# A change to a kernel

A Trainium2 kernel in Tile. Each change is traced through the code before it is run; then its result is given, and at the end why.

## The reference

~~~python
import jax, jax.numpy as jnp
from jax import lax
import numpy as np
D_MODEL = 1024
BATCH = 1
SEQ = 1024
DEPTH = 1
DEC_BATCH = 1
DEC_SEQ = 32
PAST_LEN = 512
CHUNK = 64
C_CONV = D_MODEL // 2
CONV_WIDTH = 31
N_HEADS = 8
HEAD_DIM = 64
D_ATTN = N_HEADS * HEAD_DIM
D_FF = 4 * D_MODEL
Q_BLOCK = 128
LN_EPS = 1e-5
ATTN_SCALE = HEAD_DIM ** -0.5
NEG_INF = -1e30
DN_ALPHA = (2 * DEPTH) ** 0.25
DN_BETA = (8 * DEPTH) ** -0.25
OFF_GLU = 0
OFF_Q = OFF_GLU + 2 * C_CONV
OFF_K = OFF_Q + D_ATTN
OFF_V = OFF_K + D_ATTN
OFF_F = OFF_V + D_ATTN
OFF_G = OFF_F + N_HEADS
D_IN = OFF_G + 2 * D_MODEL
kernel_name = "conformer_conv_fox_gated_hybrid_step"
def _layer_norm(x, g, b):
    xf = x.astype(jnp.float32)
    mu = jnp.mean(xf, axis=-1, keepdims=True)
    var = jnp.mean(jnp.square(xf - mu), axis=-1, keepdims=True)
    y = (xf - mu) * lax.rsqrt(var + LN_EPS) * g.astype(jnp.float32) + b.astype(jnp.float32)
    return y.astype(x.dtype)
def _in_proj(x, w_in, b_f):
    bsz, t, _ = x.shape
    p = jnp.einsum('btd,de->bte', x, w_in)
    u = p[..., OFF_GLU:OFF_GLU + C_CONV] * jax.nn.sigmoid(p[..., OFF_GLU + C_CONV:OFF_Q])
    q = p[..., OFF_Q:OFF_K].reshape(bsz, t, N_HEADS, HEAD_DIM)
    k = p[..., OFF_K:OFF_V].reshape(bsz, t, N_HEADS, HEAD_DIM)
    v = p[..., OFF_V:OFF_F].reshape(bsz, t, N_HEADS, HEAD_DIM)
    logf = jax.nn.log_sigmoid(p[..., OFF_F:OFF_G].astype(jnp.float32) + b_f.astype(jnp.float32))
    g_conv = jax.nn.sigmoid(p[..., OFF_G:OFF_G + D_MODEL])
    g_attn = jax.nn.sigmoid(p[..., OFF_G + D_MODEL:D_IN])
    return u, q, k, v, logf, g_conv, g_attn
def _conv_branch(u_ext, w_dw, b_dw, ln_g, ln_b, w_out):
    y = lax.conv_general_dilated(
        u_ext, w_dw[:, None, :].astype(u_ext.dtype), window_strides=(1,), padding='VALID',
        dimension_numbers=('NWC', 'WIO', 'NWC'), feature_group_count=C_CONV)
    y = jax.nn.silu(_layer_norm(y + b_dw, ln_g, ln_b))
    return jnp.einsum('btc,cd->btd', y, w_out)
def _fox_attend(q, k, v, cq, ck, q_pos, k_pos):
    s = jnp.einsum('bqhd,bkhd->bhqk', q, k).astype(jnp.float32) * ATTN_SCALE
    bias = jnp.swapaxes(cq, 1, 2)[:, :, :, None] - jnp.swapaxes(ck, 1, 2)[:, :, None, :]
    mask = k_pos[None, :] <= q_pos[:, None]
    s = jnp.where(mask, s + bias, NEG_INF)
    p = jax.nn.softmax(s, axis=-1)
    return jnp.einsum('bhqk,bkhd->bqhd', p.astype(v.dtype), v)
def _fox_prompt(q, k, v, logf):
    bsz, t = q.shape[:2]
    c = jnp.cumsum(logf, axis=1)
    k_pos = jnp.arange(t)
    def block(i):
        start = i * Q_BLOCK
        qb = lax.dynamic_slice_in_dim(q, start, Q_BLOCK, axis=1)
        cb = lax.dynamic_slice_in_dim(c, start, Q_BLOCK, axis=1)
        return _fox_attend(qb, k, v, cb, c, start + jnp.arange(Q_BLOCK), k_pos)
    o = lax.map(block, jnp.arange(t // Q_BLOCK))
    return jnp.moveaxis(o, 0, 1).reshape(bsz, t, D_ATTN)
def _fox_sample(q, k, v, logf, cache_k, cache_v, cache_logf):
    bsz, t = q.shape[:2]
    past = cache_k.shape[1]
    k_all = jnp.concatenate([cache_k, k], axis=1)
    v_all = jnp.concatenate([cache_v, v], axis=1)
    c = jnp.cumsum(jnp.concatenate([cache_logf.astype(jnp.float32), logf], axis=1), axis=1)
    o = _fox_attend(q, k_all, v_all, c[:, past:], c, past + jnp.arange(t), jnp.arange(past + t))
    return o.reshape(bsz, t, D_ATTN)
def _tail(x, y_conv, o_attn, g_conv, g_attn, w_attn_out, w_o, ln1_g, ln1_b, w_up, w_down, ln2_g, ln2_b):
    y_attn = jnp.einsum('bte,ed->btd', o_attn, w_attn_out)
    mix = jnp.einsum('btd,de->bte', g_conv * y_conv + g_attn * y_attn, w_o)
    x1 = _layer_norm(DN_ALPHA * x + mix, ln1_g, ln1_b)
    h = jnp.square(jax.nn.relu(jnp.einsum('btd,df->btf', x1, w_up)))
    return _layer_norm(DN_ALPHA * x1 + jnp.einsum('btf,fd->btd', h, w_down), ln2_g, ln2_b)
def setup_inputs(seed: int = 0) -> dict:
    key = jax.random.key(seed)
    ks = jax.random.split(key, 24)
    f32 = jnp.float32
    def nrm(k, shape, scale):
        return jax.random.normal(k, shape, f32) * scale
    return {
        "x_prompt": nrm(ks[0], (BATCH, SEQ, D_MODEL), 1.0),
        "x_sample": nrm(ks[1], (DEC_BATCH, DEC_SEQ, D_MODEL), 1.0),
        "cache_conv": nrm(ks[2], (DEPTH, DEC_BATCH, CONV_WIDTH - 1, C_CONV), 0.5),
        "cache_k": nrm(ks[3], (DEPTH, DEC_BATCH, PAST_LEN, N_HEADS, HEAD_DIM), 1.0),
        "cache_v": nrm(ks[4], (DEPTH, DEC_BATCH, PAST_LEN, N_HEADS, HEAD_DIM), 1.0),
        "cache_logf": jax.nn.log_sigmoid(3.0 + nrm(ks[5], (DEPTH, DEC_BATCH, PAST_LEN, N_HEADS), 1.0)),
        "w_in": nrm(ks[6], (DEPTH, D_MODEL, D_IN), D_MODEL ** -0.5),
        "b_f": 3.0 + nrm(ks[7], (DEPTH, N_HEADS), 0.5),
        "w_dw": nrm(ks[8], (DEPTH, CONV_WIDTH, C_CONV), CONV_WIDTH ** -0.5),
        "b_dw": nrm(ks[9], (DEPTH, C_CONV), 0.02),
        "ln_conv_g": 1.0 + nrm(ks[10], (DEPTH, C_CONV), 0.02),
        "ln_conv_b": nrm(ks[11], (DEPTH, C_CONV), 0.02),
        "w_conv_out": nrm(ks[12], (DEPTH, C_CONV, D_MODEL), C_CONV ** -0.5),
        "w_attn_out": nrm(ks[13], (DEPTH, D_ATTN, D_MODEL), D_ATTN ** -0.5),
        "w_o": nrm(ks[14], (DEPTH, D_MODEL, D_MODEL), DN_BETA * D_MODEL ** -0.5),
        "ln1_g": 1.0 + nrm(ks[15], (DEPTH, D_MODEL), 0.02),
        "ln1_b": nrm(ks[16], (DEPTH, D_MODEL), 0.02),
        "w_up": nrm(ks[17], (DEPTH, D_MODEL, D_FF), D_MODEL ** -0.5),
        "w_down": nrm(ks[18], (DEPTH, D_FF, D_MODEL), DN_BETA * D_FF ** -0.5),
        "ln2_g": 1.0 + nrm(ks[19], (DEPTH, D_MODEL), 0.02),
        "ln2_b": nrm(ks[20], (DEPTH, D_MODEL), 0.02),
    }
def reference(x_prompt, x_sample, cache_conv, cache_k, cache_v, cache_logf,
              w_in, b_f, w_dw, b_dw, ln_conv_g, ln_conv_b, w_conv_out, w_attn_out, w_o,
              ln1_g, ln1_b, w_up, w_down, ln2_g, ln2_b):
    xp, xs = x_prompt, x_sample
    conv_p, k_p, v_p, lf_p = [], [], [], []
    conv_s, k_s, v_s, lf_s = [], [], [], []
    hist = CONV_WIDTH - 1
    for l in range(DEPTH):
        u, q, k, v, logf, gc, ga = _in_proj(xp, w_in[l], b_f[l])
        u_ext = jnp.pad(u, ((0, 0), (hist, 0), (0, 0)))
        y_conv = _conv_branch(u_ext, w_dw[l], b_dw[l], ln_conv_g[l], ln_conv_b[l], w_conv_out[l])
        o_attn = _fox_prompt(q, k, v, logf)
        xp = _tail(xp, y_conv, o_attn, gc, ga, w_attn_out[l], w_o[l],
                   ln1_g[l], ln1_b[l], w_up[l], w_down[l], ln2_g[l], ln2_b[l])
        conv_p.append(u_ext[:, -hist:])
        k_p.append(k)
        v_p.append(v)
        lf_p.append(logf)
        u, q, k, v, logf, gc, ga = _in_proj(xs, w_in[l], b_f[l])
        u_ext = jnp.concatenate([cache_conv[l].astype(u.dtype), u], axis=1)
        y_conv = _conv_branch(u_ext, w_dw[l], b_dw[l], ln_conv_g[l], ln_conv_b[l], w_conv_out[l])
        o_attn = _fox_sample(q, k, v, logf, cache_k[l], cache_v[l], cache_logf[l])
        xs = _tail(xs, y_conv, o_attn, gc, ga, w_attn_out[l], w_o[l],
                   ln1_g[l], ln1_b[l], w_up[l], w_down[l], ln2_g[l], ln2_b[l])
        conv_s.append(u_ext[:, -hist:])
        k_s.append(k)
        v_s.append(v)
        lf_s.append(logf)
    return (xp, xs,
            jnp.stack(conv_p), jnp.stack(k_p), jnp.stack(v_p), jnp.stack(lf_p),
            jnp.stack(conv_s), jnp.stack(k_s), jnp.stack(v_s), jnp.stack(lf_s))
_drawn_inputs = setup_inputs
def setup_inputs(seed=0):
    import zlib
    import numpy as np
    out = dict(_drawn_inputs(seed))
    spreads = {}
    factors = {'cache_logf': 54.624,
     'b_dw': 8.0,
     'ln_conv_g': 23.718,
     'ln_conv_b': 24.564,
     'ln1_g': 2.745,
     'ln1_b': 2.741,
     'ln2_g': 8.194,
     'ln2_b': 8.374,
     'cache_k': 3.655}
    for name, (base, spread) in spreads.items():
        noise = np.random.default_rng([zlib.crc32(name.encode()), seed]).standard_normal(out[name].shape)
        drawn = base * np.exp(spread * noise) if base else spread * noise
        out[name] = __import__('jax').numpy.asarray(drawn.astype(out[name].dtype))
    for name, factor in factors.items():
        out[name] = (out[name] * factor).astype(out[name].dtype)
    return out
~~~

## The kernel

This version passes the check below. Parts that the changes do not touch are left out, as marked.

~~~python
from itertools import chain
from contextlib import ExitStack, contextmanager
import numpy as np
import concourse.bass as bass
from concourse import mybir
from concourse._compat import with_exitstack
F32 = mybir.dt.float32
F32R = mybir.dt.float32r
BF16 = mybir.dt.bfloat16
AF = mybir.ActivationFunctionType
ALU = mybir.AluOpType
AX = mybir.AxisListType
PSUM = bass.MemoryType.PSUM
P = 128
D = 1024
SEQ = 1024
DEC = 32
T = SEQ + DEC
NCH = 3
CH = T // NCH
PAST = 512
NKS = PAST + DEC
# ... lines 23 to 25 left out
H = 8
DH = 64
D_FF = 4096
# ... lines 29 to 31 left out
KD = D // P
NJ = C_CONV // P
UE = HIST + SEQ + HIST + DEC
NC = SEQ + HIST + DEC
CC = NC // 3
NT = SEQ // P
FB = 4
NFB = D_FF // P // FB
RW = 1040
VW = 260
RB = 4
RAWB = 4
GA = 6
# ... lines 45 to 47 left out
YM = 2
# ... lines 49 to 52 left out
GB = 2
ROWS = range(NT)
MUS = "n2"
SBIAS = 0
VBIAS = 1000
RBIAS = 1000
KM = 3
PSUB = (0, 2)
# ... lines 61 to 72 stand in the diff
PRM = {}
NPRM = 0
for _name, _w in (("w_dw", NJ * WID), ("b_dw", NJ), ("lcg", NJ), ("lcb", NJ), ("l1g", KD),
                  ("l1b", KD), ("l2g", KD), ("l2b", KD), ("bf", H)):
    PRM[_name] = NPRM
    NPRM += _w
class Issue:
    def __init__(self, nc):
        self.nc = nc
        self.t = dict.fromkeys(("pe", "act", "dve", "pool", "dma"), 0.0)
        self.at, self.free, self.last = {}, {}, {}
        self.background = []
        self.filler, self.quota = [], 0.0
# ... lines 86 to 174 left out
    def dma(self, out, in_, queue=None):
        self.run("dma", max(450, Issue.size(out) * out.shape[0] * 4 / 360), [out], [in_])
        out, in_ = (t.bitcast(F32) if t.dtype == F32R else t for t in (out, in_))
        (queue or self.nc.sync).dma_start(out, in_)
# ... lines 179 to 181 left out
        self.nc.tensor.matmul(ps, lhsT=w, rhs=x, start=start, stop=stop)
# ... lines 183 to 185 left out
    def act(self, out, in_, func, bias=None, **kw):
        aps = [] if bias is None else [bias]
        self.run("act", self.size(in_) * 0.81 + (62 if self.psum(in_) else 103) + 93 * len(aps),
                 [out] + [v for k, v in kw.items() if k == "accum_out"], [in_] + aps)
        if bias is not None:
            kw["bias"] = bias
        self.nc.scalar.activation(out, in_, func, **kw)
# ... lines 193 to 195 left out
    def tt(self, out, a, b, op, eng="dve"):
        n = self.size(out)
        self.run(eng, n * 1.01 + 80 if eng == "dve" else n * 1.97 + 150, [out], [a, b])
        (self.nc.vector if eng == "dve" else self.nc.gpsimd).tensor_tensor(out, a, b, op)
# ... lines 200 to 211 left out
    def tile(self, shape, dtype, name, tag=None, bufs=1):
        if tag is None:
            return self.pool.tile(shape, dtype, name=name)
        t = self.pool.tile(shape, dtype, name=name, tag=tag, bufs=bufs)
        used = self.used.setdefault(tag, [])
        used.append(t.tensor.name)
        if len(used) > bufs:
            self.issue.free[used[-1]] = self.issue.last.get(used[-1 - bufs], 0.0) + 60
        return t
def col(t, k):
    return t[:, k * P:(k + 1) * P]
def f32(t):
    return t.bitcast(F32)
@with_exitstack
def hybrid_layer(ctx: ExitStack, tc, io):
    nc = tc.nc
    I = Issue(nc)
    dma, mm, act, cp, tt, ts, stt = I.dma, I.mm, I.act, I.cp, I.tt, I.ts, I.stt
    ADD, SUB, MUL, MAX, MIN = ALU.add, ALU.subtract, ALU.mult, ALU.max, ALU.min
# ... lines 231 to 237 left out
    chunks = [slice(c * CH, (c + 1) * CH) for c in range(NCH)]
    qk_s = {n: tc.dram_tile([H * DH, T], F32, name=f"{n}_s") for n in ("qh", "ql", "kh", "kl")}
    v_s = tc.dram_tile([H, P, NT, P], F32, name="v_s")
    vn_s = tc.dram_tile([H, DEC, P], F32, name="vn_s")
    c_s = tc.dram_tile([4, P, P], F32, name="c_s")
    g_s = tc.dram_tile([16, P, T], F32, name="g_s")
# ... lines 244 to 250 stand in the diff
    eps = const.tile([P, 1], F32, name="eps")
    nc.gpsimd.memset(eps, EPS)
    tiny = const.tile([P, 1], F32, name="tiny")
    act(tiny, eps, AF.Sigmoid)
    def par(name, j):
        return prm[:, PRM[name] + j:PRM[name] + j + 1]
    plan = [io["w_in"][m] for j in range(NJ) for m in (NJ + j, j)]
    plan += [io["w_v"][half, g] for half in range(2) for g in range(2)]
    plan += [io["w_in"][m + j] for j in range(4) for m in (8, 12)]
    plan += [io["w_in"][16 + m] for m in range(16)]
# ... lines 261 to 267 stand in the diff
    held = dict(raw=0, parts=0)
    kept = {NWO + m: lambda m=m: [row(7 + m + n, f"{x}_wo{m}") for n, x in enumerate(("whi", "wlo"))] for m in range(1, KD, 2)}
    class Weights:
        def __init__(self):
            self.raw, self.parts, self.taken, self.done, self.halves = [], [], 0, 0, 0
            self.engine, self.limit = "dve", NWO + 1
        def load(self):
            i = len(self.raw)
            held["raw"] += 1
            self.raw.append(ring.tile([P, RW // 2], F32, tag="raw", bufs=RAWB, name=f"raw{i}"))
            w = plan[i // 2]
            n = w.shape[1] // 2
            dma(self.raw[i][:, :n], w[:, i % 2 * n:(i % 2 + 1) * n])
        def split(self):
            i = self.halves
            self.halves += 1
            if i % 2 == 0:
                if i // 2 in kept:
                    self.parts.append(kept[i // 2]())
                else:
                    held["parts"] += 1
                    self.parts.append([ring.tile([P, RW], F32R, tag=x, bufs=RB, name=f"{x}{i // 2}") for x in ("whi", "wlo")])
            n = plan[i // 2].shape[1] // 2
            hi, lo = (t[:, i % 2 * n:(i % 2 + 1) * n] for t in self.parts[-1])
            raw = self.raw[i][:, :n]
# ... lines 293 to 303 left out
        def take(self):
            self.ahead()
            i = self.taken
            while self.halves < 2 * i + 2:
                if len(self.raw) == self.halves:
                    self.load()
                self.split()
            self.taken += 1
            return self.parts[i]
# ... lines 313 to 316 left out
    class Sums:
        def __init__(self, units):
            self.units, self.n, self.raw, self.sums, self.src, self.parts, self.pool = units, -5, {}, {}, {}, {}, None
        def load(self, u, i):
            if u < len(self.units):
                t = ring.tile([P, RW // 2], F32, tag="raw", bufs=RAWB, name=f"sraw{u}_{i}")[:, :512]
                dma(t, self.units[u][i])
                self.raw[u, i] = t
# ... lines 325 to 328 left out
        def step(self):
# ... lines 330 to 332 left out
            if u < len(self.units):
                raw = [self.raw.get((u, i)) for i in range(4)]
# ... lines 335 to 344 left out
                if (n + 5) % 2 == 0:
                    self.tiles = [ring.tile([P, RW], F32R, tag=x, bufs=RB, name=f"s{x}{n + 5}") for x in ("whi", "wlo")]
# ... lines 347 to 356 left out
    W = Weights()
# ... lines 358 to 360 left out
    I.always = W.ahead
    def mm3(ps, terms, late=False, low=False):
        order = [(0, i, j) for i in range(len(terms)) for j in range(3)]
        if late:
            order.sort(key=lambda o: o[2] == 2)
        if low:
            order.sort(key=lambda o: o[2] == 1)
        n = len(order)
        for s, (_, i, j) in enumerate(order):
            wh, wl, xh, xl = terms[i]
            mm(ps, wl if j == 2 else wh, xl if j == 1 else xh, s == 0, s == n - 1)
            if s % (8 if low else 6) == (7 if low else 5) and s < n - 1:
                yield False
        yield True
    def dense(ps, terms, late=False):
        for _ in mm3(ps, terms, late):
            I.service()
    xp = ctx.enter_context(pool("x"))
    def row(i, name, dtype=F32R):
        return xp.tile([P, T], dtype, tag=f"x{i}", bufs=1, name=name)
    xh = [row(k, f"xh{k}") for k in range(KD)]
# ... lines 382 to 388 stand in the diff
            parts = {}
            for c in range(NCH):
                if c not in parts:
                    two = range(c, NCH) if split and c == NCH - 2 else (c,)
                    for b in two:
                        ps = banks(f"g{m}_{b}")[:, :CH]
                        parts[b] = ps, mm3(ps, on_x(w, b), low=len(two) > 1)
                    if len(two) > 1:
                        for b in two:
                            for _ in range(2):
                                next(parts[b][1])
                                yield None
                        xh_read()
                ps, steps = parts[c]
                for last in steps:
                    if not last:
# ... lines 405 to 411 stand in the diff
    with pool("conv") as pv_, pool("a") as pa, pool("pa", space=PSUM) as psa:
        num = [0]
        def bank(name):
            num[0] += 1
            return psa.tile([P, 512], F32, tag="acc", bufs=8, name=f"ps_{name}_{num[0]}")
        def x_stream():
            raw = []
            def issue():
                i = len(raw)
                if i < 4 * NCH:
                    r = pa.tile([P, 2, CH], F32, tag="xr", bufs=XB, name=f"xr{i}")
                    dma(r, io["x"][2 * (i % 4):2 * (i % 4) + 2, :, chunks[i // 4]].rearrange("k p t -> p k t"))
                    raw.append(r)
            W.load()
            issue()
            W.load()
            for _ in range(XB - 1):
                issue()
                if len(raw) == 4:
                    W.load()
                    W.load()
            W.split()
# ... lines 434 to 449 left out
        ps = bank("warm")[:, :256]
        for _ in range(WARM):
# ... lines 452 to 500 left out
        def conv():
# ... lines 502 to 509 left out
            tiles = [[ca[j][:, cs] for j in range(NJ)] for cs in blocks]
# ... lines 511 to 520 left out
            for c in range(3):
# ... lines 522 to 524 left out
                sq = []
                for i, t in enumerate(tiles[c]):
                    tt(t, t, mu, SUB)
                    sq.append(pv_.tile([P, CC], F32, tag="lnsq", bufs=4, name=f"sq{i}_c{c}"))
# ... lines 529 to 619 left out
        for half in range(2):
            ws = [W.take() for g in range(2)]
            for t in range(9):
                tk = slice(t * P, (t + 1) * P) if t < 8 else slice(T - P, T)
                ps = bank("v")[:, :VW]
                terms = []
# ... lines 626 to 638 left out
                hs = slice(4 * half, 4 * half + 4)
# ... lines 640 to 648 left out
        for m in range(4):
            for name in "qk":
# ... lines 651 to 665 left out
                W.drop()
        for _ in gates(range(GA), bank, pa, "sig", 4):
            I.service()
        I.flush()
    yr = {t: [] for t in ("sh", "sl", "oh", "ol")}
    yw, yc, folded = [], [], []
    def load_o(k):
        for i, t in enumerate(("oh", "ol")):
            yr[t].append(row(8 + 3 * i + k, f"y{t}{k}"))
            dma(yr[t][k], o_s[i][k * P:(k + 1) * P, :])
    def y_terms(b, m, c):
        w = yw[m]
        return [(col(w[0], 4 * b + k), col(w[1], 4 * b + k), h[:, chunks[c]], l[:, chunks[c]])
                for k, (h, l) in enumerate(zip(yr["so"[b] + "h"], yr["so"[b] + "l"]))]
    W.engine = "pool"
    ctx_g = ExitStack()
    pg = ctx_g.enter_context(pool("g", side="right"))
    last_o = [pg.tile([P, T], F32R, name=f"yo{x}3") for x in "hl"]
    g_rows = {}
    def load_gates(m, where, bufs):
        g_rows[m] = [where.tile([P, T], F32, tag=f"gr{i}", bufs=bufs, name=f"yg{i}_{m}") for i in range(2)]
        for i in range(2):
# ... lines 688 to 757 stand in the diff
            def rows(name):
                return qk_s[name][hr, new].rearrange("(n p) t -> p n t", n=2)
            dma(heads(k1)[0:DH, :, PAST:], rows("kh"))
            dma(heads(k1)[DH:P, :, PAST:], rows("kh"))
            dma(heads(k2)[0:DH, :, PAST:], rows("kl"))
            dma(sqv[0][0:DH], rows("qh"))
            dma(sqv[0][DH:P], rows("ql"))
            dma(sqv[1][0:DH], rows("qh"))
            for n in range(2):
                dma(k2[DH:DH + 2, n * NKS:n * NKS + PAST].rearrange("s (t i) -> s t i", i=P), crows[0][2 * g + n, :, 8:12, :])
            dma(heads(k2)[DH:DH + 2, :, PAST:], crows[0][hs, :, 12, 0:DEC].rearrange("h s i -> s h i"))
            dma(sqv[1][DH + 2:DH + 4], crows[1][hs, :, 12, 0:DEC].rearrange("h s i -> s h i"))
            vv = v.rearrange("p (n t) e -> p n t e", n=2)
            dma(vv[0:DEC, :, 4, :], vn_s[hs].rearrange("h p e -> p h e"))
            raw = pb.tile([P, 2, PAST], F32, tag="ckr", bufs=1, name=f"ckr{g}")
            dma(raw, io["cache_k"][hs].rearrange("h p t -> p h t"))
            rv = pb.tile([P, 2, 4, DH], F32, tag="cvr", bufs=1, name=f"cvr{g}")
            dma(rv, io["cache_v"][hs].rearrange("h p t e -> p h t e"))
            def parts():
                kh = heads(k1)[:, :, 0:PAST]
                for n in range(2):
                    yield [raw]
                    cp(kh[:, n, :], raw[:, n, :])
                    tt(heads(k2)[0:DH, n, 0:PAST], raw[0:DH, n, :], f32(kh[0:DH, n, :]), SUB, "pool")
                for n in range(2):
                    yield [rv]
                    cp(vv[:, n, 0:4, 0:DH], rv[:, n])
# ... lines 785 to 796 stand in the diff
            if n < len(units):
                kind, h = units[n]
                loaded[n] = (load_head if kind == "prompt" else load_cached)(h, n)
        def softmax_a(ps, n, tag):
            mn = pb.tile([P, 1], F32, tag="mn", bufs=4, name=f"mn_{tag}")
            I.run("dve", n * 1.01 + 80, [mn], [ps])
            nc.vector.tensor_reduce(mn, ps, axis=AX.X, op=MIN)
            p = pb.tile([P, SEQ], F32, tag="p", bufs=3, name=f"p_{tag}")[:, :n]
            rs = pb.tile([P, 1], F32, tag="rs", bufs=4, name=f"rs_{tag}")
# ... lines 806 to 810 left out
        def fold(pv, n, tag, outs, parts=1, into=None):
            at = 0 if into is None else into[0]
            pr = slice(at, at + DH)
            a, b = (pb.tile([P, 256], F32, tag=x, bufs=1, name=f"{x}_{tag}")[pr, :parts * n] for x in ("oa", "ob"))
            act(a, pv[0:DH, :parts * n], AF.Copy)
            act(b, pv[DH:P, :parts * n], AF.Copy)
# ... lines 817 to 833 left out
        class Rows:
            def __init__(self, ops, h, r, pair):
                self.ops, self.h, self.r, self.pair, self.n = ops, h, r, pair, (r + 1) * P
            def scores(self):
                k1, k2, q1, q2, _ = self.ops
# ... lines 839 to 887 left out
        class Stream:
            def __init__(self, ops, g):
                self.ops, self.g = ops, g
            def scores(self):
                k1, k2, q1, q2, _ = self.ops
# ... lines 893 to 906 left out
            def turn(self):
# ... lines 908 to 911 left out
                for dst, k0, k1 in ((t[:, 0], 0, 4), (t[:, 1, 0:1], 4, 5)):
                    pt = psb.tile([P, 4, P], F32, tag="tr", bufs=2, name=f"ps_str{g}_{k0}")
                    I.fill(p, pt)
                    for kt in range(k0, k1):
                        r = min(P, NKS - kt * P)
                        I.tr(pt[0:r, kt - k0, :], p[:, kt * P:kt * P + r], ident)
                    src = pt[0:r, 0:k1 - k0, 0:2 * DEC]
                    hi, lo = dst[0:r, :, 0:2 * DEC], dst[0:r, :, 2 * DEC:]
                    act(hi, src, AF.Copy)
                    self.rest.append((lo, src, f32(hi)))
            def values(self):
# ... lines 923 to 925 left out
                out = pv[:, 0:4 * DEC].rearrange("p (i n q) -> p n i q", i=2, n=2)
                for n in range(2):
                    for kt in range(5):
                        r = P if kt < 4 else DEC
                        x = self.t[kt].rearrange("p (i n q) -> p n i q", i=2, n=2)[0:r, n]
                        mm(out[:, n], v[0:r, 5 * n + kt, :], x, kt == 0, kt == 4)
# ... lines 932 to 938 stand in the diff
                    load(n + 1)
                    yield Stream(ops, h)
                    continue
                for i, r in enumerate(ROWS):
                    if i % 2 == 0:
                        pair = []
                    if i == 2:
                        load(n + 1)
# ... lines 947 to 949 left out
        I.quota = Q0
        for a0 in chain(work(), (None,) * 3):
            I.quota += ((16 - GA + YM / 2) * 12 - Q0) / (H * NT + H // 2)
# ... lines 953 to 974 left out
    cblocks = [slice(b * CB, (b + 1) * CB) for b in range(NB)]
    num = [0]
    bank_pool, ln_pool = [None], [None]
# ... lines 978 to 989 left out
    def tmp(tag, bufs, name):
        return ln_pool[0].tile([P, LNW], F32, tag=tag, bufs=bufs, name=name)
    def run_sum(cs, m, s, tag, eng="dve"):
# ... lines 993 to 1016 left out
    def norm_out(cs, tag, s, emit, need=()):
        turned.append(False)
        return norm_steps(cs, tag, s, emit, [s, *need], len(turned) - 1)
    def norm_steps(cs, tag, s, emit, need, nth):
        n = cs.stop - cs.start
        tiles = [a[:, cs] for a in acc]
# ... lines 1023 to 1028 left out
        total, sq = None, []
# ... lines 1030 to 1048 left out
    with pool("ps1", space=PSUM) as bank_pool[0]:
        yo = [cbank("yo", "mu", 2)[:, :CB]]
        with pool("y") as py:
# ... lines 1052 to 1070 left out
            for n, (m, b) in enumerate(order):
                if b == 0 and 0 < m < KD - 2:
                    load_gates(m + 2, py, 2)
                while first and len(ahead) < (5 if n < YM * NB else 1):
# ... lines 1075 to 1077 left out
                    ps = cbank("yc")[:, :CB]
                    dense(ps, y_part(0, fm, cblocks[fb]))
                    ahead.append(ps)
                ps = yo.pop() if yo else cbank("yo", "mu", 2)[:, :CB]
                dense(ps, y_part(1, m, cblocks[b]))
                prod = [g[:, cblocks[b]] for g in g_rows[m]]
                for g in prod:
                    act(g, g, AF.Sigmoid)
                tt(prod[0], yc[m][:, cblocks[b]] if m < YM else ahead.pop(0), prod[0], MUL)
                tt(prod[1], ps, prod[1], MUL)
                tt(prod[0], prod[0], prod[1], ADD)
                if merged:
                    split(*merged.pop())
                merged.append((prod[0], m, b))
                if b == NB - 1:
                    W.drop()
            split(*merged.pop())
        ctx_g.close()
        acc = [row(m, f"acc{m}", F32) for m in range(KD)]
        xt = {}
        W.limit, W.engine = NPLAN, "dve"
# ... lines 1099 to 1107 stand in the diff
                if i < len(xorder):
                    m, b = xorder[i]
                    xrs.append(tmp("xr", 3, f"xr2_{i}"))
                    dma(xrs[-1], io["x"][m, :, cblocks[b]])
            tl, th = {}, {}
            step_b = const.tile([P, 4], F32, name="step_b")
            tt(step_b, prm[:, PRM["l1b"] + 4:PRM["l1b"] + 8], prm[:, PRM["l1b"]:PRM["l1b"] + 4], SUB)
            def combine():
                for n, i in enumerate((2, 1, 3, 4)):
                    tl[i] = [row(8 + 2 * n + k, f"tl{i}_{k}") for k in range(2)]
                t1, t2 = slice(0, 2 * CB), slice(2 * CB, T)
                late = []
                def second():
                    while late:
                        i, k, t, hi = late.pop(0)
                        tt(tl[i][k // 2][:, k % 2 * 2 * CB:(k % 2 + 1) * 2 * CB], t, f32(hi), SUB)
                def put(i, k, t, m, cs):
                    if m not in th:
                        th[m] = row(m, f"th{m}")
                    act(th[m][:, cs], t, AF.Copy)
# ... lines 1128 to 1152 left out
            for group in GROUPS:
                sums = {}
                for m in range(KD):
                    again = m in wk
                    w = wk[m] if again else W.take()
                    for b in group:
                        load_x(taken + 2)
                        taken += 1
                        ps = cbank("o")[:, :CB]
                        dense(ps, [(col(w[0], k), col(w[1], k), *mt[b].both(k)) for k in range(KD)])
                        stt(acc[m][:, cblocks[b]], xrs.pop(0), ALPHA, ps, MUL, ADD)
# ... lines 1164 to 1170 stand in the diff
                    xt[b] = xc
                    def emit(m, rstd, tiles, xc=xc, b=b):
                        stt(tiles[m], tiles[m], par("l1g", m), rstd, MUL, MUL)
                        for m in range(max(m - 1, 0), m if m < KD - 1 else KD):
                            t = tiles[m]
                            hi, lo = xc.both(m)
                            act(hi, t, AF.Identity, bias=par("l1b", m))
# ... lines 1178 to 1189 stand in the diff
                        second_half()
            halves = []
            def second_half():
                sp, r, f, b = halves.pop(0)
                tt(sp[:, 1, :], r, f32(sp[:, 0, :]), SUB)
                dma(hp_s[f][:, :, cblocks[b]], sp)
            order = [(f, b) for b in ORDER for f in range(4)] + [(f, b) for f in range(4, 2 * NPL) for b in ORDER]
            sums = combine()
            for n, (f, b) in enumerate(order):
                if len(ws) == f:
                    ws.append(W.take())
                I.finish(x1_norm[b])
                if n >= len(order) - NB:
                    for i in ((0, 1, 2, 3), (), (), ())[n - len(order)]:
                        S.load(0, i)
                    for _ in range((0, 1, 2, 2)[n - len(order)]):
# ... lines 1206 to 1223 stand in the diff
            for _ in sums:
                pass
            while pending:
                rest()
            second_half()
            I.flush()
    def grid(ap):
# ... lines 1231 to 1234 left out
    def product(name, terms):
        ps = pair_bank(name)
        for s, half in enumerate(terms):
            out = ps[:, s, :CB]
            for n, (wh, wl, h, l) in enumerate(half):
                mm(out, wh, h, n == 0, False)
                mm(out, wh, l, False, False)
                mm(out, wl, h, False, n == len(half) - 1)
        return ps[:, :, :CB]
    def x_op(i):
        def get(s, k):
            t1, t2 = cblocks[s], cblocks[2 + s]
            if i in (0, 1, 5):
                return xt[s if i < 2 else 2 + s].both(k if i == 0 else k + 4)
# ... lines 1249 to 1255 stand in the diff
        kind, *at = places[i]
        if kind == "quad":
            return [quad(at[0], x, at[1], f"{name}_").rearrange("p k t -> p (k t)") for x in "hl"]
        if kind == "row":
            return [row(14 + n, f"{name}_{n}") for n in range(2)]
        where = pw if at[0] < 2 else pd
        return [where.tile([P, T], F32R, tag=f"own{at[0]}{n}", bufs=1, name=f"{name}_{n}") for n in range(2)]
    def load_h():
        n = len(loaded)
        if n < 7 * NKB:
            u = unit(f"hu{n}", n % 12)
            for s in range(2):
# ... lines 1268 to 1276 stand in the diff
        def hidden(name):
            return ph.tile([P, 2, CB], F32, tag="r", bufs=8, name=name)
        def parts(r, dst, name, order):
            sp = []
            def first():
                sp.append(ph.tile([P, 2, 2, CB], F32R, tag="sp", bufs=4, name=name))
                act(sp[0].rearrange(order)[:, 0], r, AF.Copy)
            def second():
                hi, lo = (sp[0].rearrange(order)[:, i] for i in range(2))
                tt(lo, r, f32(hi), SUB)
                dma(dst, sp[0] if order.startswith("p s") else sp[0].rearrange("p h s x -> p h (s x)"))
            return first, second
        def operands(name, rs, dst):
            r11, r12, r21, r22 = rs
            t3 = []
            def less(a, b):
                return lambda: tt(a, a, b, SUB)
            def third():
                t3.append(ph.tile([P, 2, CB], F32, tag="t3", bufs=1, name=f"t3_{name}"))
                tt(t3[0], r22, r12, SUB)
# ... lines 1297 to 1320 left out
        for p in PAIRS:
# ... lines 1322 to 1341 left out
            rs, kb, fp = [r11, r12, r21, r22], p // 2 - (NFB - NKB), p % 2
# ... lines 1343 to 1358 left out
            t = pd.tile([P, 2 * CB], F32, tag="x1r", bufs=2, name=f"x1r{m}_{cs.start}")
# ... lines 1360 to 1390 left out
        extra, wd, pw = iter(()), [], None
        pair_bank("skip")
        for kb in range(NKB):
            if kb == 1:
                extra = residual()
            for g in range(2):
                end = kb == NKB - 1 and g == 1
                if end:
                    extra = chain(combined(0), combined(1))
                    x1s = {q: x1_half(2 * q + 1, half2) for q in range(2)}
                for i in range(7):
                    wh, wl = S.step()
                    next(extra, None)
                    if steps:
                        for f in steps.pop(0):
                            f()
                    elif pw is None:
# ... lines 1408 to 1410 left out
                        pd = ctx_d.enter_context(pool("d"))
                    u = loaded[7 * kb + i]
                    for n in range(2):
                        q = 2 * g + n
                        ps = product(f"d{i}", [[(col(wh, 2 * n + f), col(wl, 2 * n + f), u[s][:, 2 * f * CB:(2 * f + 1) * CB],
                                                 u[s][:, (2 * f + 1) * CB:(2 * f + 2) * CB]) for f in range(2)] for s in range(2)])
                        v = total(q, i).rearrange("p (s x) -> p s x", s=2)
                        if kb == 0:
                            act(v, ps, AF.Copy)
                        else:
# ... lines 1421 to 1428 stand in the diff
                        W.limit = NPLAN + (1, 1.5, 1.5, 2, 3, 4, 4)[i]
                        W.ahead()
        for _ in range(4):
            wd.append(W.take())
        for _ in extra:
            pass
        x1s.update({q: x1_half(2 * q + 1, half2) for q in (2, 3)})
        for _ in chain(combined(2), combined(3)):
            pass
# ... lines 1438 to 1440 left out
    ln_pool[0] = ctx.enter_context(pool("l2"))
    LNW, LNQ = max(TAIL), 3
    W.limit = len(plan)
    def output(cs, new=False):
        n = cs.stop - cs.start
        if new:
            out = [row(8 + k, f"out{k}", F32)[:, :2 * n].rearrange("p (k t) -> p k t", k=2) for k in range(4)]
        def emit(m, rstd, tiles):
            t = tiles[m]
# ... lines 1450 to 1469 left out
    def down_first(cs, tiles):
        ps = [cbank("dn")[:, :cs.stop - cs.start] for _ in range(tiles)]
        parts = [mm3(p, down_terms(m, cs)) for m, p in enumerate(ps)]
# ... lines 1473 to 1480 left out
    for i, cs in enumerate(tail):
# ... lines 1482 to 1498 left out
    tiles = [a[:, cs] for a in acc]
    nth, sq, var, s, held_ps = len(turned), [], None, None, {}
# ... lines 1501 to 1532 left out
    ps = cbank("var_last", "var", 1)[:, :n]
# ... lines 1534 to 1539 left out
    early, late = RDVE
# ... lines 1541 to 1553 left out
def _laid_out(inputs):
    a = {n: np.asarray(v) for n, v in inputs.items()}
    c = np.ascontiguousarray
    def tiles(w):
# ... lines 1558 to 1569 left out
    r["w_o"] = tiles(a["w_o"][0])
# ... lines 1571 to 1588 left out
def kernel(**inputs):
# ... lines 1590 to 1593 left out
    arrays, io = {}, {}
    for name, a in _laid_out(inputs).items():
        arrays[f"in_{name}_dram"] = a
        io[name] = nc.dram_tensor(f"in_{name}_dram", a.shape, F32, kind="ExternalInput").ap()
    for name, shape in _OUTS:
        io[name] = nc.dram_tensor(f"out_{name}_dram", shape, F32, kind="ExternalOutput").ap()
# ... lines 1600 to 1615 left out
~~~

## The check

Each version is built for the chip and then run in the instruction-level simulator with its race detector on. The run must end, and the outputs must be finite and agree with the reference within bounds. A version can fail by a data race, a semaphore race, a deadlock, NaN or inf, wrong values, a read of memory that it has not written, or a refusal by the build. The simulator fills memory that was never written with NaN and refuses most reads of bytes that still belong to an earlier tile. Tile gives a tile its slot at its first write; tiles of one tag take their slots in the order in which the code first writes them, while other ready work may be reordered; a deadlock over slots is found when the kernel is built.

## Change 1, to the kernel above

~~~diff
--- before.py
+++ after.py
@@ -61,12 +61,14 @@
 SPOOL = (4, 5)
 RSUB = (3, 4, 5, 6, 7)
 RDVE = ((0, 1), (2,))
-TAIL = (384, 384, 288)
+TAIL = (352, 352, 352)
 CB = T // 4
 NB = 4
 GROUPS = ((0, 2), (1,), (3,))
 ORDER = (0, 2, 1, 3)
 NPL = 3
+NLATE = 4
+WO_AGAIN = (0, 6)
 PAIRS = (*range(4, 15), 3, 15)
 NKB = 6
 NMARGIN = 2000.0
@@ -244,7 +246,7 @@
     s_s = [tc.dram_tile([NJ, P, T], F32, name=f"s{i}_s") for i in range(2)]
     x1_s = tc.dram_tile([KD, P, T], F32, name="x1_s")
     h_s = [[tc.dram_tile([P, 2, 2, 2, CB], F32, name=f"h{b}_{i}_s") for i in range(7)] for b in range(NKB)]
-    hp_s = [tc.dram_tile([P, 2, T], F32, name=f"hp{i}_s") for i in range(4 * (NFB - NKB))]
+    hp_s = [tc.dram_tile([P, T] if i < NLATE else [P, 2, T], F32, name=f"hp{i}_s") for i in range(4 * (NFB - NKB))]
     o_s = [tc.dram_tile([H * DH, T], F32, name=f"o{i}_s") for i in range(2)]
     ident = const.tile([P, P], F32, name="ident")
     prm = const.tile([P, NPRM], F32, name="prm")
@@ -261,7 +263,7 @@
     plan += [io["w_y"][m] for m in range(KD)]
     NWO = len(plan)
     plan += [io["w_o"][m] for m in range(KD)]
-    plan += [io["w_o"][m] for _ in range(2) for m in (0, 6)]
+    plan += [io["w_o"][m] for _ in range(2) for m in WO_AGAIN]
     plan += [io["w_up"][f] for f in range(2 * NPL)]
     NPLAN = len(plan)
     plan += [io["w_down"][fb, og] for og in range(4) for fb in range(NFB - NKB)]
@@ -382,7 +384,7 @@
     xl = [row(KD + k, f"xl{k}") for k in range(KD)]
     def on_x(w, c, rows=None):
         return [(col(w[0], k), col(w[1], k), xh[k][:, chunks[c]], xl[k][:, chunks[c]]) for k in range(KD)]
-    def gates(tiles, banks, staging, tag, bufs, xh_read=None, queue=None):
+    def gates(tiles, banks, staging, tag, bufs, xh_read=None):
         for m in tiles:
             w = W.take()
             split = xh_read is not None and m == tiles[-1]
@@ -405,7 +407,7 @@
                         yield None
                 g = staging.tile([P, CH], F32, tag=tag, bufs=bufs, name=f"gt{m}_{c}")
                 act(g, ps, AF.Copy)
-                dma(g_s[m, :, chunks[c]], g, queue)
+                dma(g_s[m, :, chunks[c]], g)
                 if c == NCH - 1:
                     W.drop()
                 yield None
@@ -688,70 +690,39 @@
             dma(g_rows[m][i], g_s[KD * i + m])
     with pool("b") as pb, pool("pb", space=PSUM) as psb:
         k2s, q2s = [], []
-        for i in range(2):
+        def constants(i):
             k2 = pb.tile([P, 2 * NKS], F32R, name=f"k2_{i}")
-            nc.vector.memset(f32(k2[DH:P, :]), 1.0)
+            nc.gpsimd.memset(f32(k2[DH:P, :]), 1.0)
             q2 = pb.tile([P, SEQ], F32R, name=f"q2_{i}")
             nc.gpsimd.memset(f32(q2[DH:P, :]), 0.0)
-            dma(q2[DH:DH + 2, :], k2[DH:DH + 2, 0:SEQ])
+            nc.gpsimd.memset(f32(q2[DH:DH + 2, :]), 1.0)
             k2s.append(k2)
             q2s.append(q2)
-        sq = [pb.tile([P, 2 * (P + DEC)], F32R, name=f"sq{i}") for i in range(2)]
-        sqv = [t.rearrange("p (n x) -> p n x", n=2)[:, :, 0:DEC] for t in sq]
-        sq1, sq2 = ([t[:, 0:P], t[:, P:2 * P]] for t in sq)
-        for t in sq:
-            nc.gpsimd.memset(f32(t), 0.0)
-        dma(sqv[1][DH:DH + 2], k2s[0][DH:DH + 2, 0:2 * DEC].rearrange("p (n x) -> p n x", n=2))
         crows = [c_s[2 * i:2 * i + 2].rearrange("s (t h) i -> h s t i", h=H) for i in range(2)]
         new = slice(SEQ, T)
         def bbank(name):
             return psb.tile([P, 512], F32, tag="acc", bufs=2, name="ps_" + name)
-        def load_s():
-            for i, t in enumerate(("sh", "sl")):
-                for k in range(4):
-                    yr[t].append(row(4 * i + k, f"y{t}{k}"))
-            for cs in chunks:
-                for k in range(4):
-                    for i, t in enumerate(("sh", "sl")):
-                        dma(yr[t][k][:, cs], s_s[i][k, :, cs])
-        def early():
-            for k in range(min(3, len(folded) // 2)):
-                load_o(k)
-            for m in range(YM):
-                yw.append(W.take())
-                yc.append(row(14 + m, f"yc{m}", F32))
-                for c in range(NCH):
-                    terms = y_terms(0, m, c)
-                    yield [t for t4 in terms for t in t4]
-                    ps = bbank(f"yc{m}_{c}")[:, :CH]
-                    for last in mm3(ps, terms):
-                        if not last:
-                            yield None
-                    act(yc[m][:, chunks[c]], ps, AF.Copy)
-                    yield None
-        I.filler.append([gates(range(GA, 16), bbank, pb, "g", GB, load_s, nc.scalar), None])
-        I.filler.append([early(), None])
         def load_head(h, i):
             hr = slice(h * DH, (h + 1) * DH)
-            k1 = pb.tile([P, 2 * NKS], F32R, tag="k1", bufs=2, name=f"k1_{h}")
-            q1 = pb.tile([P, SEQ], F32R, tag="q1", bufs=2, name=f"q1_{h}")
+            k1 = pb.tile([P, 2 * NKS], F32R, tag=f"k1{i % 2}", bufs=1, name=f"k1_{h}")
+            q1 = pb.tile([P, SEQ], F32R, tag=f"q1{h % 2}", bufs=1, name=f"q1_{h}")
             k2, q2 = k2s[i % 2], q2s[h % 2]
-            v = pb.tile([P, 10, P], F32R, tag="v", bufs=2, name=f"v_{h}")
-            dma(k1[0:DH, 0:SEQ], qk_s["kh"][hr, 0:SEQ])
-            dma(k1[DH:P, 0:SEQ], qk_s["kh"][hr, 0:SEQ])
-            queue = nc.scalar if h == 0 else None
+            v = pb.tile([P, 10, P], F32R, tag=f"v{i % 2}", bufs=1, name=f"v_{h}")
+            queue = nc.gpsimd if h == 0 else None
+            dma(k1[0:DH, 0:SEQ], qk_s["kh"][hr, 0:SEQ], queue)
+            dma(k1[DH:P, 0:SEQ], qk_s["kh"][hr, 0:SEQ], queue)
             dma(q1[0:DH], qk_s["qh"][hr, 0:SEQ], queue)
             dma(q1[DH:P], qk_s["ql"][hr, 0:SEQ], queue)
-            dma(k2[0:DH, 0:SEQ], qk_s["kl"][hr, 0:SEQ])
-            dma(k2[DH:DH + 2, 0:SEQ].rearrange("s (t i) -> s t i", i=P), crows[0][h, :, 0:NT, :])
+            dma(k2[0:DH, 0:SEQ], qk_s["kl"][hr, 0:SEQ], queue)
+            dma(k2[DH:DH + 2, 0:SEQ].rearrange("s (t i) -> s t i", i=P), crows[0][h, :, 0:NT, :], queue)
             dma(q2[0:DH], qk_s["qh"][hr, 0:SEQ], queue)
             dma(q2[DH + 2:DH + 4, :].rearrange("s (t i) -> s t i", i=P), crows[1][h, :, 0:NT, :], queue)
             dma(v[:, 0:NT, :], v_s[h])
             return k1, k2, q1, q2, v
         def load_cached(g, i):
-            k1 = pb.tile([P, 2 * NKS], F32R, tag="k1", bufs=2, name=f"sk1_{g}")
+            k1 = pb.tile([P, 2 * NKS], F32R, tag=f"k1{i % 2}", bufs=1, name=f"sk1_{g}")
             k2 = k2s[i % 2]
-            v = pb.tile([P, 10, P], F32R, tag="v", bufs=2, name=f"sv_{g}")
+            v = pb.tile([P, 10, P], F32R, tag=f"v{i % 2}", bufs=1, name=f"sv_{g}")
             hs, hr = slice(2 * g, 2 * g + 2), slice(2 * g * DH, 2 * (g + 1) * DH)
             def heads(t):
                 return t.rearrange("p (n x) -> p n x", n=2)
@@ -785,12 +756,46 @@
                     tt(vv[:, n, 0:4, DH:P], rv[:, n], f32(vv[:, n, 0:4, 0:DH]), SUB, "pool")
             I.add(parts(), "cached")
             return k1, k2, sq1, sq2, v
+        constants(0)
+        first_head = load_head(0, 0)
+        constants(1)
+        sq = [pb.tile([P, 2 * (P + DEC)], F32R, name=f"sq{i}") for i in range(2)]
+        sqv = [t.rearrange("p (n x) -> p n x", n=2)[:, :, 0:DEC] for t in sq]
+        sq1, sq2 = ([t[:, 0:P], t[:, P:2 * P]] for t in sq)
+        for t in sq:
+            nc.gpsimd.memset(f32(t), 0.0)
+        dma(sqv[1][DH:DH + 2], k2s[0][DH:DH + 2, 0:2 * DEC].rearrange("p (n x) -> p n x", n=2))
+        def load_s():
+            for i, t in enumerate(("sh", "sl")):
+                for k in range(4):
+                    yr[t].append(row(4 * i + k, f"y{t}{k}"))
+            for cs in chunks:
+                for k in range(4):
+                    for i, t in enumerate(("sh", "sl")):
+                        dma(yr[t][k][:, cs], s_s[i][k, :, cs])
+        def early():
+            for k in range(min(3, len(folded) // 2)):
+                load_o(k)
+            for m in range(YM):
+                yw.append(W.take())
+                yc.append(row(14 + m, f"yc{m}", F32))
+                for c in range(NCH):
+                    terms = y_terms(0, m, c)
+                    yield [t for t4 in terms for t in t4]
+                    ps = bbank(f"yc{m}_{c}")[:, :CH]
+                    for last in mm3(ps, terms):
+                        if not last:
+                            yield None
+                    act(yc[m][:, chunks[c]], ps, AF.Copy)
+                    yield None
+        I.filler.append([gates(range(GA, 16), bbank, pb, "g", GB, load_s), None])
+        I.filler.append([early(), None])
         units = []
         for h in range(H):
             units.append(("prompt", h))
             if 2 <= h < 6:
                 units.append(("cached", h - 2))
-        loaded = {}
+        loaded = {0: first_head}
         def load(n):
             if n == len(units) - 1:
                 load_gates(0, pg, 1)
@@ -932,7 +937,6 @@
                 fold(pv, 2 * DEC, f"s{g}", [(slice(n * DEC, (n + 1) * DEC),
                                              (slice((2 * g + n) * DH, (2 * g + n + 1) * DH), new)) for n in range(2)], 2)
         def work():
-            load(0)
             for n, (kind, h) in enumerate(units):
                 ops = loaded.pop(n)
                 if kind == "cached":
@@ -1099,9 +1103,8 @@
         S.pool = ctx_s.enter_context(pool("s", side="right"))
         with pool("l1") as ln_pool[0]:
             LNW, LNQ = CB, 2
-            for n in range(2):
-                kept[NWO + 2 + 2 * n] = lambda n=n: [ln_pool[0].tile([P, T], F32R, tag=f"d{n}", bufs=2, name=f"{x}_wo{2 + 2 * n}")
-                                                     for x in ("whi", "wlo")]
+            for n, m in enumerate(m for m in range(0, KD, 2) if m not in WO_AGAIN):
+                kept[NWO + m] = lambda n=n, m=m: [ln_pool[0].tile([P, T], F32R, tag=f"d{n}", bufs=2, name=f"{x}_wo{m}") for x in ("whi", "wlo")]
             xrs = []
             xorder = [(m, b) for g in GROUPS for m in range(KD) for b in g]
             def load_x(i):
@@ -1164,7 +1167,7 @@
                         sums[b] = run_sum(cblocks[b], m, sums.get(b), f"n1_{b}")
                     if not again:
                         W.drop()
-                    if m not in (0, 6):
+                    if m not in WO_AGAIN:
                         wk[m] = w
                 for b in group:
                     xc = Big(f"x1_{b}", b)
@@ -1178,12 +1181,12 @@
                             dma(x1_s[m, :, cblocks[b]], t)
                             stt(lo, t, par("l1b", m), f32(hi), ADD, SUB)
                     x1_norm[b] = (I.add(norm_out(cblocks[b], f"n1_{b}", sums[b], emit), f"n1_{b}"))
-            ws, pending, held_r = [], [], []
+            ws, pending = [], []
             def rest():
                 if pending:
                     r, f, b = pending.pop(0)
                     act(r, r, AF.Square)
-                    sp = ln_pool[0].tile([P, 2, CB], F32R, tag="spp", bufs=3, name=f"spp{f}_{b}")
+                    sp = ln_pool[0].tile([P, 2, CB], F32R, tag="spp", bufs=2, name=f"spp{f}_{b}")
                     act(sp[:, 0, :], r, AF.Copy)
                     halves.append((sp, r, f, b))
                     if len(halves) > 1:
@@ -1206,18 +1209,16 @@
                         S.step()
                 ps = cbank("up")[:, :CB]
                 dense(ps, [(col(ws[f][0], k), col(ws[f][1], k), *xt[b].both(k)) for k in range(KD)])
-                if n < 16:
-                    if n % 4 == 0:
-                        held_r.append(ln_pool[0].tile([P, T], F32, tag=f"d{n // 8}", bufs=2, name=f"r{n}"))
-                    r = held_r[-1][:, n % 4 * CB:(n % 4 + 1) * CB]
+                r = tmp("rp", 5, f"r{f}_{b}")
+                act(r, ps, AF.Relu)
+                if f < NLATE:
+                    dma(hp_s[f][:, cblocks[b]], r)
                 else:
-                    r = tmp("rp", 3, f"r{f}_{b}")
-                act(r, ps, AF.Relu)
-                pending.append((r, f, b))
+                    pending.append((r, f, b))
                 if n >= 12:
                     for _ in range(2):
                         next(sums, None)
-                for _ in range(0 if n < 8 else 1 if 12 <= n < 16 or n > 18 else 2):
+                if len(pending) > 1:
                     rest()
                 if b == ORDER[-1]:
                     W.drop()
@@ -1249,7 +1250,7 @@
             n = {2: 2, 3: 1, 4: 3, 6: 4}[i]
             return {1: th[k][:, t2], 2: th[4 + k][:, t2], 3: th[k][:, t1], 4: th[4 + k][:, t1]}[n], tl[n][k // 2][:, (k % 2 * 2 + s) * CB:(k % 2 * 2 + s + 1) * CB]
         return get
-    loaded, hs = {}, []
+    loaded, hs = {}, {}
     places = [("quad", 2 + n, 0) for n in range(2)] + [("quad", n, half) for half in range(2) for n in range(2)]
     places += [("quad", 2 + n, 1) for n in range(2)] + [("row",)] + [("own", n) for n in range(3)]
     def unit(name, i):
@@ -1268,9 +1269,27 @@
                 dma(u[s], h_s[n // 7][n % 7][:, s].rearrange("p f h x -> p (f h x)"))
             loaded[n] = u
     def load_hs(f, i):
-        hs.append(unit(f"hs{f}", i))
+        hs[f] = unit(f"hs{f}", i)
         for n in range(2):
             dma(hs[f][n], hp_s[f][:, n, :])
+    def late_hs():
+        last = []
+        for f in range(NLATE):
+            hs[f] = unit(f"hs{f}", 6 + f)
+            parts = [[t[:, n * 2 * CB:(n + 1) * 2 * CB] for t in hs[f]] for n in range(2)]
+            raw = [pd.tile([P, 2 * CB], F32, tag="x1r", bufs=2, name=f"hr{f}_{n}") for n in range(2)]
+            if last:
+                tt(*last.pop(), SUB)
+            for n in range(2):
+                dma(raw[n], hp_s[f][:, n * 2 * CB:(n + 1) * 2 * CB])
+            yield
+            for n in range(2):
+                act(raw[n], raw[n], AF.Square)
+                act(parts[n][0], raw[n], AF.Copy)
+            tt(parts[0][1], raw[0], f32(parts[0][0]), SUB)
+            last.append((parts[1][1], raw[1], f32(parts[1][0])))
+            yield
+        tt(*last.pop(), SUB)
     with pool("ps2", space=PSUM) as psd:
         ctx_h, ctx_d = ExitStack(), ExitStack()
         ph = ctx_h.enter_context(pool("h"))
@@ -1421,8 +1440,13 @@
                             tt(v, ps, v, ADD)
                     if g == 1 or kb == 0 and i == 0:
                         load_h()
-                    if kb == NKB - 1 and g == 0 and 0 < i < 6:
-                        load_hs(i - 1, 5 + i)
+                    if (kb, g, i) == (NKB - 2, 1, 3):
+                        extra = chain(extra, late_hs())
+                    if (kb, g, i) == (NKB - 1, 0, 6):
+                        for _ in extra:
+                            pass
+                        for f in range(NLATE, 5):
+                            load_hs(f, 6 + f)
                     if end:
                         if 0 < i < 4:
                             load_hs(4 + i, i - 1)
~~~

### Trace

1. Hunks in order.
 - Constants: `TAIL` becomes three 352s; `NLATE = 4` and `WO_AGAIN = (0, 6)` are new.
 - `hp_s[0..3]` shrink to [P, T].
 - The plan and `kept` use `WO_AGAIN`.
 - `gates` loses `queue`.
 - Attention setup: `constants(i)` fills `k2_i`/`q2_i` with gpsimd memsets; tags k1, q1 and v split by parity; head 0 loads on the gpsimd queue. The order is now `constants(0)`, `load_head(0, 0)`, `constants(1)`, then `sq`; `load(0)` leaves `work()`.
 - Up phase: `held_r` goes; "rp" 3 to 5 buffers, "spp" 3 to 2; f < 4 stores the relu raw.
 - `hs` becomes a dict; `late_hs` squares and splits through "x1r"; the d loop chains it in.

2. `TAIL`: 352·3 = 1056 = T, the earlier sum. 352 fp32 is 1408 B, inside a 2 KiB bank. `out` rows use 2·352 = 704 of 1056 columns. The tail code that consumes it is partly left out; the printed sizes fit.

3. `kept`: even m outside (0, 6) gives m = 2 with n = 0 and m = 4 with n = 1. Keys NWO+2 and NWO+4 and tags d0 and d1 are exactly the old ones.

4. Up phase ring. `order` has 16 entries with f = 0..3, then 8 with f = 4, 5. For f < 4 the chain is relu into "rp", then `dma(hp_s[f][:, cblocks[b]], r)`, a 2-D slice of a 2-D tile, so shapes agree. `pending` first fills at n = 16. At n = 17 `rest()` takes entry 16; at n = 18 it takes 17, and `second_half()` frees 16. When r of n is written, n−1 and n−2 may be alive: 3 of 5 slots. "spp" at entry k+1 needs k−1 released, and `second_half` on k−1 is traced before it, so 2 slots suffice. After the loop one `rest()` and the last `second_half()` clear all. Space: +2·1056 B for rp, −2112 B for spp, net zero.

5. `hp_s` ranks. `second_half` stores 3-D slices, only for f ≥ 4 now. `load_hs` uses `[:, n, :]` for f = 4 and, through `load_hs(4 + i, i - 1)`, for f = 5, 6, 7. All are 3-D tiles. `late_hs` reads f = 0..3 as 2-D.

6. `late_hs` places: could `unit(..., 6 + f)` wait on a place still to be read? Units hu30..hu34 hold places 6..10, that is kb = 4, i = 2..6. The generator is chained at (4, 1, 3), so its first step comes no earlier than (4, 1, 4), after hu30's last product at (4, 1, 2). hs1 comes no earlier than (4, 1, 6), hs2 no earlier than (5, 0, 1), hs3 no earlier than (5, 0, 3). Each follows the last read of hu31, hu32 and hu33. hs4 at (5, 0, 6) follows hu34. No reader is traced behind a waiting writer.

7. "x1r" with two slots. For f = 1 both `raw` tiles are created, then `tt(*last.pop(), SUB)` reads the old second raw, then the DMAs write the new ones. A slot is assigned at first write, so the order suffices. The values follow the other path: Square, Copy to hi, subtract to lo. Halves of 2·264 = 528 columns cover T = 1056.

8. `hs` as a dict: the code that reads it for the down projection is left out; the printed accesses index by f, and keys 0..7 are all set.

9. Attention constants. `constants(0)` writes 1.0 to `k2_0` rows 64..127, 0.0 to `q2_0` rows 64..127, then 1.0 to `q2_0` rows 64..65. Tile orders the overlapping memsets. For q2 the ones formerly came by DMA from `k2`; the memset gives the same bytes.

10. `first_head = load_head(0, 0)`: `k2 = k2s[0]`, `q2 = q2s[0]`, both present after `constants(0)`. `crows` is defined above. `loaded = {0: first_head}` feeds `loaded.pop(0)`, replacing `load(0)`. The gpsimd queue carries F32 to F32 after the bitcast in `dma`. k1 and v tags alternate by unit index, q1 by head, as `k2s[i % 2]` and `q2s[h % 2]` do.

11. Moved read: `dma(sqv[1][DH:DH + 2], k2s[0][DH:DH + 2, 0:2 * DEC]...)`. Which bytes does it find? The old order was memset of ones in `k2`, this DMA, and only later `load(0)` in `work()`. The new order puts `load_head(0, 0)` between. That function executes `dma(k2[DH:DH + 2, 0:SEQ].rearrange(...), crows[0][h, :, 0:NT, :], queue)`, which overwrites `k2_0` rows 64..65, columns 0..1023, with head 0's two cumulative-gate rows. Columns 0..63 lie inside that range.

12. Could ordering rescue it? Tile records the write from `crows` first and the `sq` DMA as a read after it, so the semaphores enforce exactly the wrong value on every schedule. There is no race: the read is defined, finite, and belongs to the same live tile `k2_0`.

13. Is `sqv[1]` rows 64..65 rewritten? `load_cached` is printed in full. It writes `sqv[0][0:DH]`, `sqv[0][DH:P]`, `sqv[1][0:DH]` and `sqv[1][DH + 2:DH + 4]`. Rows 64..65 are not among them. The memset of `sq` comes before the DMA. The bad values therefore stay for all four cached units.

14. Effect. In `load_cached`, `k2` rows 64..65 carry `crows[0]` of the keys, and `sq` rows 66..67 carry `crows[1]` against the ones left in `k2` rows 66..67. Rows 64..65 of the query side must be ones for the key bias to enter with weight 1, as `nc.gpsimd.memset(f32(q2[DH:DH + 2, :]), 1.0)` gives for prompt heads. Now the weight is head 0's first 64 cumulative values, one column per (n, query). With `b_f` near 3, steps are about 0.05, so weights run from roughly 0.05 in size upward, and the lo row multiplies the lo part by nearly zero. `cache_logf` is scaled by 54.6, so the key bias dominates these softmaxes; changing its weight moves the attention distribution heavily.

15. NaN? The added products are finite, and `softmax_a` takes a row extremum (`tensor_reduce` with MIN) before the exponential; its remaining lines are left out. Finite wrong probabilities are the natural outcome, reaching `xs` through `fold`, `w_attn_out` and the tail.

16. Weighing: steps 2 to 10 leave no race, deadlock, space or bounds fault on the printed lines. Step 11 is certain on every schedule: the ones for `sq` are copied after head 0's load has replaced them. The forecast is that the run will end with finite outputs and the sample output will disagree with the reference.

Verdict before the run: it gives wrong values (chance of passing: 4 in 100).

### Result

The version gave wrong values.

~~~text
output 0 (1, 1024, 1024): relative error 1.166e-06 (under 2e-2 is asked for); farthest at (0, 779, 639): -4.5077056884765625 for -4.5077691078186035
output 1 (1, 32, 1024): relative error 6.623e-02 (under 2e-2 is asked for); farthest at (0, 7, 527): -8.108163833618164 for -5.766493320465088
output 2 (1, 1, 30, 512): relative error 4.173e-07 (under 2e-2 is asked for); farthest at (0, 0, 29, 474): 2.2207272052764893 for 2.2207298278808594
output 3 (1, 1, 1024, 8, 64): relative error 3.241e-07 (under 2e-2 is asked for); farthest at (0, 0, 612, 4, 9): 1.5232830047607422 for 1.5232855081558228
output 4 (1, 1, 1024, 8, 64): relative error 3.237e-07 (under 2e-2 is asked for); farthest at (0, 0, 672, 1, 55): -0.37837961316108704 for -0.3783818483352661
output 5 (1, 1, 1024, 8): relative error 2.472e-06 (under 2e-2 is asked for); farthest at (0, 0, 886, 1): -0.5752427577972412 for -0.5752468109130859
output 6 (1, 1, 30, 512): relative error 5.262e-07 (under 2e-2 is asked for); farthest at (0, 0, 21, 183): 1.689314365386963 for 1.6893178224563599
output 7 (1, 1, 32, 8, 64): relative error 4.329e-07 (under 2e-2 is asked for); farthest at (0, 0, 3, 1, 0): -2.011888027191162 for -2.0118908882141113
output 8 (1, 1, 32, 8, 64): relative error 4.300e-07 (under 2e-2 is asked for); farthest at (0, 0, 1, 2, 31): 2.026122570037842 for 2.0261197090148926
output 9 (1, 1, 32, 8): relative error 2.547e-06 (under 2e-2 is asked for); farthest at (0, 0, 8, 7): -0.31431257724761963 for -0.31431517004966736
~~~

## Trying a fix

Step 11 found this fault: the ones for `sqv[1]` are copied from `k2s[0]` after head 0's load. Only output 1 breaches its bound, at 6.623e-02, as step 15's path to `xs` implies. `k2s[1]` still holds ones there, so it can supply them.

~~~diff
--- before.py
+++ after.py
@@ -765,5 +765,5 @@
         for t in sq:
             nc.gpsimd.memset(f32(t), 0.0)
-        dma(sqv[1][DH:DH + 2], k2s[0][DH:DH + 2, 0:2 * DEC].rearrange("p (n x) -> p n x", n=2))
+        dma(sqv[1][DH:DH + 2], k2s[1][DH:DH + 2, 0:2 * DEC].rearrange("p (n x) -> p n x", n=2))
         def load_s():
             for i, t in enumerate(("sh", "sl")):
~~~

`constants(1)` fills `k2_1` rows 64..127 with ones before this copy, and unit 1 loads only inside `work()`, so the copy finds ones and that load waits for it. The new source has the same shape and type and takes no space. The order of the early loads stays. Output 0 already agrees, which speaks for the new late hidden path; a second fault in the cached units remains possible but unlikely. Chance of passing: 95 in 100.

The patched version passed the check.

This confirms that the ones were missing from the copy, since the patch changes nothing but its source; the patched version was not run on a chip. The patch cures the fault: `sqv[1]` again receives ones, and no part of the change is given up. The copy now depends on `constants(1)` instead of head 0's load of `k2_0`, and `load(1)` must wait until the copy has read `k2_1`.

## Why change 1 failed

The rule comes from the code and from how Tile orders accesses: a read gets the last write traced before it on its bytes, and the semaphores enforce that order whether or not it is the one intended. Before the change the copy was protected by its place, after the memset of ones and before any head load, because `load(0)` ran only inside `work()`. A chip would compute the same wrong sample output (not run).

The trace in hindsight. The forecast was right, by the real cause. Step 11 decided it, and steps 12 and 13 hold: neither ordering nor a later write restores the ones. Step 1 overstates one detail, since head 0's `dma(v[:, 0:NT, :], v_s[h])` takes no `queue` and stays on the sync queue. The result bears out step 15's forecast of finite outputs with the sample output wrong. The prompt output within its bound, and then the passing patched version, support steps 4 to 8 on the up phase, `late_hs` and the dict `hs`. Step 14's size of the weights, "roughly 0.05", is an estimate from `b_f` that no message confirms. Steps 2, 8 and 15 leaned on left-out lines for the tail, the down-projection reader and the rest of `softmax_a`.

To carry over. When a load is hoisted above setup code, list every later read of the buffers it writes; a copy that used a freshly set constant region as its source will now copy loaded data if the load writes that region and is now traced before the copy, with every dependency correctly synchronised.
